# A change to a kernel

A Trainium2 kernel in raw Bass. Each change is traced through the code before it is run; then its result is given, and at the end why.

## The inputs

From the reference program:

~~~python
D_MODEL = 1024
BATCH = 1
SEQ = 256
DEPTH = 2
GRID_W = 64
CTX_LEN = 256
EPS = 1e-6
HEAD_DIM = 64
ATT_HEADS = D_MODEL // 128
ATT_KV_HEADS = ATT_HEADS // 4
ATT_GROUP = ATT_HEADS // ATT_KV_HEADS
WINDOW = 128
BLOCK = 128
ROPE_THETA = 10000.0
ATT_W = ATT_HEADS * HEAD_DIM
KV_W = ATT_KV_HEADS * HEAD_DIM
GLA_HEADS = D_MODEL // 256
GLA_DK = 64
GLA_DV = 64
GLA_LOWRANK = 16
GLA_TAU = 16.0
GLA_CHUNK = 64
GLA_KW = GLA_HEADS * GLA_DK
GLA_VW = GLA_HEADS * GLA_DV
CONV_CH = D_MODEL // 4
CONV_K = 3
MIX_W = ATT_W + GLA_VW + CONV_CH
IN_SIZES = (ATT_W, KV_W, KV_W, GLA_KW, GLA_KW, GLA_VW, GLA_VW, GLA_VW, GLA_LOWRANK, GLA_LOWRANK, CONV_CH, CONV_CH, CONV_CH)
IN_W = ATT_W + 2 * KV_W + 2 * GLA_KW + 3 * GLA_VW + 2 * GLA_LOWRANK + 3 * CONV_CH
D_FF = ((8 * D_MODEL // 3 + 127) // 128) * 128
N_EXPERTS = 8
TOP_K = 2
D_FF_EXPERT = D_FF // 2
N_DENSE = (DEPTH + 1) // 2
N_MOE = DEPTH // 2
kernel_name = 'hybrid_parallel_heads_dit_block'
F32 = jnp.float32
def setup_inputs(seed: int = 0) -> dict:
    key = jax.random.key(seed)
    ks = jax.random.split(key, 24)
    D = D_MODEL
    nrm = lambda k, shape, s: jax.random.normal(k, shape, F32) * s
    return {
        'x': nrm(ks[0], (BATCH, SEQ, D), 1.0),
        'c': nrm(ks[1], (BATCH, D), 1.0),
        'ctx': nrm(ks[2], (BATCH, CTX_LEN, D), 1.0),
        'c_ctx': nrm(ks[3], (D,), 1.0),
        'w_mod': nrm(ks[4], (DEPTH, D, 6 * D), 0.5 * D ** -0.5),
        'b_mod': nrm(ks[5], (DEPTH, 6 * D), 0.02),
        'norm1_g': 1.0 + nrm(ks[6], (DEPTH, D), 0.05),
        'norm2_g': 1.0 + nrm(ks[7], (DEPTH, D), 0.05),
        'w_in': nrm(ks[8], (DEPTH, D, IN_W), D ** -0.5),
        'w_out': nrm(ks[9], (DEPTH, MIX_W, D), MIX_W ** -0.5),
        'attn_sink': nrm(ks[10], (DEPTH, ATT_HEADS), 0.5),
        'gla_w2_f': nrm(ks[11], (DEPTH, GLA_LOWRANK, GLA_KW), GLA_LOWRANK ** -0.5),
        'gla_b_f': nrm(ks[12], (DEPTH, GLA_KW), 0.5),
        'gla_w2_b': nrm(ks[13], (DEPTH, GLA_LOWRANK, GLA_KW), GLA_LOWRANK ** -0.5),
        'gla_b_b': nrm(ks[14], (DEPTH, GLA_KW), 0.5),
        'gla_norm_g': 1.0 + nrm(ks[15], (DEPTH, GLA_DV), 0.05),
        'conv_w': nrm(ks[16], (DEPTH, CONV_K, CONV_CH), CONV_K ** -0.5),
        'ffn_w_gu': nrm(ks[17], (N_DENSE, D, 2 * D_FF), D ** -0.5),
        'ffn_w_down': nrm(ks[18], (N_DENSE, D_FF, D), D_FF ** -0.5),
        'router_w': nrm(ks[19], (N_MOE, D, N_EXPERTS), D ** -0.5),
        'expert_w_gu': nrm(ks[20], (N_MOE, N_EXPERTS, D, 2 * D_FF_EXPERT), D ** -0.5),
        'expert_w_down': nrm(ks[21], (N_MOE, N_EXPERTS, D_FF_EXPERT, D), D_FF_EXPERT ** -0.5),
        'final_norm_g': 1.0 + nrm(ks[22], (D,), 0.05),
    }
def setup_inputs(seed=0):
    import zlib
    import numpy as np
    out = dict(_drawn_inputs(seed))
    spreads = {}
    factors = {'attn_sink': 27.296, 'gla_norm_g': 3.801}
    for name, (base, spread) in spreads.items():
        noise = np.random.default_rng([zlib.crc32(name.encode()), seed]).standard_normal(out[name].shape)
        drawn = base * np.exp(spread * noise) if base else spread * noise
        out[name] = __import__('jax').numpy.asarray(drawn.astype(out[name].dtype))
    for name, factor in factors.items():
        out[name] = (out[name] * factor).astype(out[name].dtype)
    return out
~~~

## The kernel

This version passes the check below. Parts that the changes do not touch are left out, as marked.

~~~python
from contextlib import ExitStack
import numpy as np
import concourse.bass as bass
from concourse import mybir
F32 = mybir.dt.float32
F32R = mybir.dt.float32r
I32 = mybir.dt.int32
U32 = mybir.dt.uint32
ALU = mybir.AluOpType
ACT = mybir.ActivationFunctionType
AX = mybir.AxisListType
P = 128
D = 1024
# ... lines 14 to 16 left out
NTT = T // P
EPS = 1e-6
LAYERS = 2
HEADS, HD = 8, 64
AT = HEADS * HD // P
CH = 64
NCH = T // CH
GT = 2
# ... lines 25 to 29 left out
NE = 8
MODT = 6 * D // P
UNIT = KT * P
DUNIT = FJ * P
R = 5
# ... lines 35 to 39 left out
LA, LK, LQ, AK, SB, SC, SX, AQ = 0, 1, 3, 5, 6, 8, 10, 12
def build(nc, d, out):
    ctx = ExitStack()
    with ctx:
        def sb(name, shape, dt=F32, stack=ctx):
            return stack.enter_context(nc.sbuf_tensor(name, shape, dt))
# ... lines 46 to 55 left out
        gmask = sb("gmask", [P, 2, P], I32)
# ... lines 57 to 66 left out
        w2 = sb("w2", [CH, LAYERS, GT * P])
# ... lines 68 to 73 left out
        epsc = sb("epsc", [P, 1])
# ... lines 75 to 85 left out
        decay = sb("decay", [P, 2, GT * NCH])
        gss = sb("gss", [P, NTT * 8])
        logits = sb("logits", [P, 2, NE])
# ... lines 89 to 102 left out
        gtt = sb("gtt", [P, 2, GT, T])
        gqp = sb("gqp", [P, 2, GT, T])
        gqb = sb("gqb", [P, 2, GT, T])
        gkt = sb("gkt", [P, NTT, 2, GT * P])
        gb, gkp, gk = sq, xn, hf
# ... lines 108 to 129 left out
        before = sb("before", [P, P], F32, region)
# ... lines 131 to 136 left out
        part = ExitStack()
# ... lines 138 to 143 left out
        la = sb("la", [CH, T], F32, region)
        lk = sb("lk", [P, GT, T], F32, region)
# ... lines 146 to 151 left out
        vt = sb("vt", [P, NTT, 384], F32, region)
        gate = sb("gate", [P, NTT, 512], F32, region)
        part = ExitStack()
        state = sb("state", [P, 2, NCH + 1, GT * CH], F32, part)
        am = sb("am", [P, 2, 4 * P], F32, part)
        go = sb("go", [P, NTT, 512], F32, part)
# ... lines 158 to 166 left out
        gt2 = [gtf[:, 1, :, :], gtt[:, 1, :, :]]
        ps = ctx.enter_context(nc.psum_tensor("ps", [P, 8, 512], F32))
# ... lines 169 to 176 left out
        split_used = sem("split_used")
# ... lines 178 to 195 left out
        fm_out = sems("fm_out", LAYERS)
        cx_out = sems("cx_out", LAYERS)
        v_out = sems("v_out", LAYERS)
        g_out = sems("g_out", LAYERS)
        conv_out = sem("conv_out")
        z_done = sems("z_done", LAYERS)
        abs_done = sems("abs_done", LAYERS)
        sp_ready = sems("sp_ready", LAYERS)
        d_ready = sems("d_ready", LAYERS)
        e_ready = sems("e_ready", LAYERS)
        e_used = sems("e_used", LAYERS)
        kt_done = sems("kt_done", LAYERS)
        kt_out = sems("kt_out", LAYERS)
        dec_ready = sems("dec_ready", LAYERS)
        u_done = sems("u_done", LAYERS)
        st_ready = sems("st_ready", LAYERS)
        at_done = sems("at_done", LAYERS)
        am_ready = sems("am_ready", LAYERS)
        o_done = sems("o_done", LAYERS)
        o_out = sems("o_out", LAYERS)
        ss_ready = sems("ss_ready", LAYERS)
        grs_ready = sems("grs_ready", LAYERS)
        y_ready = sems("y_ready", LAYERS)
        yT_done = sems("yT_done", LAYERS)
# ... lines 220 to 230 left out
        rope_ready = sems("rope_ready", LAYERS)
# ... lines 232 to 234 left out
        zeroed = sems("zeroed", LAYERS)
        z_out = sem("z_out")
# ... lines 237 to 279 left out
        START_PAIRS, GLA_PAIRS = M0 // 2, [8, 16]
# ... lines 281 to 292 left out
        PAIR_GLA = [MODT // 2, MODT // 2 + GLA_PAIRS[0]]
# ... lines 294 to 451 left out
        def projected(eng, l):
            eng.wait_ge(split_used, V_PROJ[l] + PROJ)
# ... lines 454 to 459 left out
        def q_col(l):
            return CTX if l else 0
# ... lines 462 to 469 left out
        def gla_tiles(dr):
            return [0, 1, 2, 3] if dr == 0 else [1, 0, 3, 2]
        def gla_chunks(dr):
            return [0, 1] if dr == 0 else [1, 0]
        def gla_pairs(l, n):
            first = 0 if l == 0 else 1
            per = GLA_PAIRS[l] // (2 * NTT)
# ... lines 477 to 482 stand in the diff
                g, half = n // 2, n % 2
                if half:
                    mod_turns(g)
# ... lines 486 to 547 left out
            def projection(l):
                def fm(v, f):
# ... lines 550 to 553 left out
                    elif f >= 2:
                        pe.wait_ge(fm_out[l], f - 1 - (AQ - SX if f - 2 >= AQ else 0))
                    if f == LK:
                        pe.wait_ge(lo_ready, v)
                        two_tiles(v - 1, ps[:, 0, :], ps[:, 1, :], lambda k: hhi[:, k, :], lambda k: hlo[:, k, :],
                                  normed(2 * l))
# ... lines 560 to 565 stand in the diff
                    for kk in range(2):
                        k = 2 * i + kk
                        for t in range(t0, NTT):
                            o = ps[:, 2 + t, 0:n]
                            wh, wl = whi[:, s, kk * n:(kk + 1) * n], wlo[:, s, kk * n:(kk + 1) * n]
                            hh, hl = hhi[:, k, t * P:(t + 1) * P], hlo[:, k, t * P:(t + 1) * P]
# ... lines 572 to 575 left out
                for n, (kind, _l, m) in enumerate(PROJ_STAGE[l]):
                    v = V_PROJ[l] + n
# ... lines 578 to 591 stand in the diff
                                pe.wait_ge(modrow_out, PAIR_GLA[0] // 2)
                            turn_pairs(l, 0)
                        elif m > AQ:
                            pe.wait_ge(fm_out[l], m - 2)
                            turn_pairs(l, m - AQ)
                    elif kind == "tv":
# ... lines 598 to 604 stand in the diff
            def turn_pairs(l, j):
                if j >= 2:
                    pe.wait_ge(rope_ready[l], j - 1)
                src = aq[:, j - 1, CTX:T] if j else ak[:, CTX:T]
                nc.tensor.matmul(ps[:, 6 + j % 2, 0:LAT], rot[:, :], src, start=True, stop=True
# ... lines 610 to 702 stand in the diff
                def scores(i):
                    t, j = todo[i]
                    if i >= 2:
                        pe.wait_ge(p_ready[l], 2 * (i - 1))
                    for kv in range(2):
                        rows = slice(HD * kv, HD * (kv + 1))
                        nc.tensor.matmul(ps[:, 2 * (i % 2) + kv, 0:keys(t) * P], aq[rows, j, t * P:(t + 1) * P],
                                         ak[rows, 0:keys(t) * P], start=True, stop=True).then_inc(s_done[l], 1)
# ... lines 711 to 914 left out
        def _(act):
            done = [0]
            def then(ins):
                done[0] += 1
                ins.then_inc(act_order, 1)
                act.wait_ge(act_order, done[0])
# ... lines 921 to 925 left out
            def mod_rows(n):
                if n % 2:
                    g = n // 2
                    act.wait_ge(mod_used, n + 1)
                    if g >= 2:
                        act.wait_ge(modT_done, g - 1)
                    nc.scalar.activation(modrow[:, g % 2, :], ps[:, 7, :], ACT.Copy).then_inc(modrow_out, 1)
# ... lines 933 to 967 left out
            def projection(l):
                c0 = q_col(l)
                for n, (kind, _l, f) in enumerate(PROJ_STAGE[l]):
                    v = V_PROJ[l] + n
                    if kind == "fm" and not SX <= f < AQ:
# ... lines 973 to 988 left out
                        nc.scalar.activation(dst, src, ACT.Copy).then_inc(fm_out[l], 1)
                    if kind == "tg" and f == 3:
                        act.wait_ge(split_used, v + 1)
                        for t in gla_reads(l):
                            nc.scalar.activation(gate[:, t, :], ps[:, 2 + t, :], ACT.Silu).then_inc(g_out[l], 1)
                        nc.scalar.preload_act_table_set("natural_log_exp_and_others")
# ... lines 995 to 1007 stand in the diff
                    nc.scalar.activation(gt1[dr][:, p, :], ps[:, 2 + 2 * dr + p, :], ACT.Abs,
                                         bias=gla_b[:, l, dr, p:p + 1]).then_inc(abs_done[l], 1)
            def softplus(l, dr):
                act.wait_ge(abs_done[l], GT * (dr + 1))
                then(nc.scalar.activation(gt1[dr], gt1[dr], ACT.Exp, scale=-1.0))
                nc.scalar.activation(gt1[dr], gt1[dr], ACT.Ln, bias=1.0).then_inc(sp_ready[l], 1)
            def key_exp(l, dr):
                act.wait_ge(d_ready[l], 2 * dr + 1)
                if dr:
                    act.wait_ge(kt_done[l], GT)
                nc.scalar.activation(gk[:, :, :], gt2[dr], ACT.Exp, scale=1.0 / TAU).then_inc(e_ready[l], 1)
                last = 0 if dr else CH - 1
                nc.scalar.activation(decay[:, dr, :],
                                     gb[:, :, :].rearrange("p g (c n) -> p (g c) n", n=CH)[:, :, last],
                                     ACT.Exp, scale=1.0 / TAU).then_inc(dec_ready[l], 1)
            def ref_exps(l, dr):
                act.wait_ge(d_ready[l], 2 * dr + 2)
                nc.scalar.activation(gt1[dr], gt2[dr], ACT.Exp, scale=1.0 / TAU).then_inc(e_ready[l], 1)
                act.wait_ge(e_ready[l], 4 * dr + 2)
                nc.scalar.activation(gt2[dr], gt2[dr], ACT.Exp, scale=-1.0 / TAU).then_inc(e_ready[l], 1)
            def query_exp(l, dr):
# ... lines 1029 to 1040 stand in the diff
                            act.wait_ge(u_done[l], NTT)
                        for c in range(2):
                            rows = slice(c * CH, (c + 1) * CH)
                            ins = nc.scalar.activation(gkt[rows, :, c, p * P:(p + 1) * P],
# ... lines 1045 to 1071 stand in the diff
                    nc.scalar.activation(hhi[:, AT + f, c0:T], ps[:, 4 + f, c0:T], ACT.Copy,
                                         scale=gla_g[:, l:l + 1]).then_inc(mixhi[l], 1)
                act.wait_ge(conv_out, 2 * l + 2)
# ... lines 1075 to 1235 left out
        def _(pool):
# ... lines 1237 to 1251 left out
            def experts():
# ... lines 1253 to 1266 left out
                for t in range(2):
                    for w in range(2):
                        nc.gpsimd.indirect_dma_start(back[:, t, w, :], None, y_rows[:, :],
                                                     bass.IndirectOffsetOnAxis(slot_at[:, t, w:w + 1], 0)
                                                     ).then_inc(back_in, 16)
            def zeros(l):
                projected(pool, l)
                for n in range(2):
                    rows = slice(CH * (1 - n), CH * (2 - n))
# ... lines 1276 to 1281 stand in the diff
                    router=router)):
# ... lines 1283 to 1292 stand in the diff
            pool.wait_ge(zeroed[1], 2)
            nc.gpsimd.dma_start(y_rows[NE * P:2 * NE * P, :].rearrange("(p a) n -> p a n", p=P),
                                back[:, 0, 0:1, :].broadcast_to([P, NE, D])).then_inc(y_zeroed, 16)
            norm_add(3)
            experts()
        @block.vector
        def _(dve):
            V = nc.vector
            done = [0]
            def then(ins):
                done[0] += 1
                ins.then_inc(dve_order, 1)
                dve.wait_ge(dve_order, done[0])
# ... lines 1306 to 1318 left out
            def mod_step(n):
                if n % 2:
                    mods_in(n // 2)
# ... lines 1322 to 1338 left out
            def projection(l):
                c0 = q_col(l)
                for n, (kind, _l, f) in enumerate(PROJ_STAGE[l]):
# ... lines 1342 to 1360 left out
                    if kind == "fm" and f > AQ:
                        rope(l, f - AQ - 1)
                    if kind == "fm" and AQ <= f < AQ + 2:
                        conv(l, f - AQ)
# ... lines 1365 to 1376 stand in the diff
                turned = rs[:, n % 2 * LAT:(n % 2 + 1) * LAT]
                dve.wait_ge(rot_done[l], n + 1)
                V.tensor_tensor(turned, ps[:, 6 + n % 2, 0:LAT], sin[:, :], ALU.mult)
                then(V.tensor_tensor(dst, dst, cos[:, :], ALU.mult))
                V.tensor_tensor(dst, dst, turned, ALU.add).then_inc(rope_ready[l], 1)
            def chunks(x):
                return x.rearrange("p g (c n) -> p (g c) n", n=CH)
            def logits_min(l, dr):
                for p in range(GT):
                    dve.wait_ge(abs_done[l], 2 * dr + p + 1)
                    ins = V.tensor_scalar(gt2[dr][:, p, :], ps[:, 2 + 2 * dr + p, :], gla_b[:, l, dr, p:p + 1], 0.0,
                                          ALU.add, ALU.min)
                    if p == GT - 1 and dr:
                        ins.then_inc(z_out, 1)
# ... lines 1391 to 1399 stand in the diff
                    if dr == 0:
                        o, m, x = gb[:, p, :], reset[:, :], gt2[dr][:, p, :]
                    else:
                        o, m, x = gb[:, p, ::-1], reset[:, :], gt2[dr][:, p, ::-1]
                    then(V.tensor_tensor_scan(o, m, x, 0.0, ALU.mult, ALU.add))
                last = 0 if dr else CH - 1
# ... lines 1406 to 1418 stand in the diff
            def queries(l, dr, dst):
                c0 = q_col(l)
                for n in range(2):
                    rows = slice(CH * n, CH * (n + 1))
                    ins = V.scalar_tensor_tensor(dst[rows, n, :, c0:T], gt1[dr][rows, :, c0:T], HD ** -0.5,
                                                 lq[rows, :, c0:T], ALU.mult, ALU.mult)
                ins.then_inc(e_used[l], 1)
            def conv(l, g):
# ... lines 1427 to 1431 left out
                then(V.scalar_tensor_tensor(y, cx[:, g, s0:2, 0:LAT], conv_w[:, l, 0, g:g + 1], y,
                                            ALU.mult, ALU.add))
                then(V.scalar_tensor_tensor(y, cx[:, g, s0:2, 2:LAT + 2], conv_w[:, l, 2, g:g + 1], y,
# ... lines 1435 to 1510 stand in the diff
                def mixed(f):
                    dve.wait_ge(mixhi[l], f + 1)
                    if f < GT:
                        ins = V.scalar_tensor_tensor(hlo[:, AT + f, c0:T], ps[:, 4 + f, c0:T], gla_g[:, l:l + 1],
# ... lines 1515 to 1769 left out
    gmask = np.stack([same & (s <= t), same & (s >= t)], 1).astype(np.int32)
# ... lines 1771 to 1792 left out
    fm, tv, tg, wo, w2 = [], [], [], [], []
# ... lines 1794 to 1796 left out
        la = np.concatenate([w[:, 2048:2064], z, w[:, 2064:2080], z, np.zeros((D, 64), w.dtype)], 1)
# ... lines 1798 to 1841 left out
~~~

## The check

Each version is built for the chip and then run in the instruction-level simulator with its race detector on. The run must end, and the outputs must be finite and agree with the reference within bounds. A version can fail by a data race, a semaphore race, a deadlock, NaN or inf, wrong values, a read of memory that it has not written, or a refusal by the build. The simulator fills memory that was never written with NaN and refuses most reads of bytes that still belong to an earlier tile. The race detector takes semaphore waits and drains, with what follows from them, as order. Queue order serves between TensorE's matmuls and transposes, except in the row-tile case below; on another engine it does not order a compute instruction's write after an earlier compute instruction's read, whatever the distance. It also counts as data races, when nothing orders them, two engines on one PSUM bank and 32-partition quadrant, reads included; two matmuls from different row tiles of one tiling mode into one bank and quadrant; and two Pool instructions in which different Q7 cores both read or both write the same 16 partitions, the cores being counted from each operand's start partition. A wait on an engine's compute instruction covers its earlier compute instructions. Most reads of SBUF or PSUM bytes last written under another tensor's name are refused, padding included.

## Change 1, to the kernel above

~~~diff
--- before.py
+++ after.py
@@ -477,6 +477,22 @@
             return [] if n < first else range(0 if n == first else n * per, (n + 1) * per)
         def gla_reads(l):
             return range(2 if l else 0, NTT)
+        def gla_steps():
+            return [(dr, step, t) for dr in range(2) for step, t in enumerate(gla_tiles(dr))]
+        def read_steps(l):
+            return [n for n, (dr, step, t) in enumerate(gla_steps()) if t in gla_reads(l)]
+        def last_tiles(l):
+            return [t for t in gla_tiles(1) if t in gla_reads(l)]
+        def norms_at(l, step):
+            if l == 0:
+                return [[], [0], [1, 2], [3]][step]
+            return [[], [0], [], [1]][step]
+        def norm_cols(l, g):
+            n = len(gla_reads(l))
+            if g == 0:
+                return slice(0, 4 * n)
+            c = 4 * (NTT + last_tiles(l)[g - 1] - gla_reads(l)[0])
+            return slice(c, c + 4)
         @block.tensor
         def _(pe):
             def mod_pair(n):
@@ -560,6 +576,10 @@
                     else:
                         fm_tile(v, ps[:, f % 2, c0:T], lambda k: hhi[:, k, c0:T], lambda k: hlo[:, k, c0:T],
                                 KT).then_inc(split_used, 1)
+                def logits(l, dr):
+                    for p in range(GT):
+                        nc.tensor.matmul(ps[:, 2 + 2 * dr + p, :], w2[32 * dr:32 * dr + 32, l, p * P:(p + 1) * P],
+                                         la[32 * dr:32 * dr + 32, :], start=True, stop=True).then_inc(z_done[l], 1)
                 def tm(v, i, n, t0):
                     pe.wait_ge(lo_ready, v + 1)
                     s = v % H
@@ -578,14 +598,12 @@
                     if kind == "fm":
                         if m != LA:
                             fm(v, m)
+                        if m == SB:
+                            pe.wait_ge(v_out[l], NTT)
+                            logits(l, 0)
                         if m == AQ:
                             pe.wait_ge(g_out[l], len(list(gla_reads(l))))
-                            for dr in range(2):
-                                for p in range(GT):
-                                    nc.tensor.matmul(ps[:, 2 + 2 * dr + p, :],
-                                                     w2[32 * dr:32 * dr + 32, l, p * P:(p + 1) * P],
-                                                     la[32 * dr:32 * dr + 32, :], start=True, stop=True
-                                                     ).then_inc(z_done[l], 1)
+                            logits(l, 1)
                             if l == 0:
                                 mod_turns(PAIR_GLA[0] // 2 - 1)
                                 pe.wait_ge(mod_out, PAIR_GLA[0] // 2 - 1)
@@ -598,7 +616,7 @@
                         tm(v, m, 384, 0)
                     else:
                         if m == 0:
-                            pe.wait_ge(v_out[l], NTT)
+                            pe.wait_ge(d_ready[l], 1)
                         tm(v, m, 512, 2 if l else 0)
                     if l == 0 and n in PROJ_PAIR:
                         mod_pair(PROJ_PAIR[n])
@@ -610,93 +628,106 @@
                                  ).then_inc(rot_done[l], 1)
             def gla(l):
                 reads = list(gla_reads(l))
-                n_u = n_at = n_o = 0
-                pe.wait_ge(fm_out[l], 14)
-                turn_pairs(l, AT)
-                for dr in range(2):
-                    if dr == 0:
-                        pe.wait_ge(fm_out[l], 14)
+                todo, rd = gla_steps(), read_steps(l)
+                issued = [0]
+                def keys_turned(dr):
                     if dr:
                         pe.wait_ge(mod_out, turned[0])
+                        pe.wait_ge(st_ready[l], 2 * NTT)
                     pe.wait_ge(e_used[l], 4 * dr + 1)
-                    if dr:
-                        pe.wait_ge(st_ready[l], 2 * NTT)
                     for p in range(GT):
                         for t in range(NTT):
                             mm = nc.tensor.transpose(ps[:, 4 * dr + p, t * P:(t + 1) * P], gk[:, p, t * P:(t + 1) * P],
                                                      ident[:, :])
                         mm.then_inc(kt_done[l], 1)
-                    pe.wait_ge(kt_out[l], GT * (dr + 1))
-                    if dr == 0:
+                def updates(n):
+                    t = todo[n][2]
+                    if n % NTT == 0:
+                        pe.wait_ge(kt_out[l], GT * (n // NTT + 1))
+                    if n == 0:
                         pe.wait_ge(zeroed[l], 1)
                         if l == 0:
                             pe.wait_ge(mod_out, MODT // 4 - 1)
-                    for step, t in enumerate(gla_tiles(dr)):
-                        if n_u == 0:
-                            pe.wait_ge(rope_ready[l], AT + 1)
-                        if n_u == 1:
-                            pe.wait_ge(z_out, l + 1)
-                        if n_u >= 2:
-                            pe.wait_ge(st_ready[l], 2 * (n_u - 1))
-                        for c in range(2):
-                            for h in range(4):
-                                p, hh = h // 2, h % 2
-                                mm = nc.tensor.matmul(
-                                    ps[CH * hh:CH * hh + CH, (6, 4)[n_u % 2], (2 * c + p) * CH:(2 * c + p + 1) * CH],
-                                    gkt[:, t, c, h * CH:(h + 1) * CH], vt[:, t, P + h * CH:P + (h + 1) * CH],
-                                    start=True, stop=True)
-                        mm.then_inc(u_done[l], 1)
-                        n_u += 1
-                        if t not in reads:
-                            for k in gla_pairs(l, n_u - 1):
-                                mod_pair(PAIR_GLA[l] + k)
-                            continue
-                        pe.wait_ge(e_used[l], 4 * dr + 3)
-                        if n_at >= 2:
-                            pe.wait_ge(am_ready[l], n_at - 1)
-                        for p in range(GT):
-                            mm = nc.tensor.matmul(ps[:, n_at % 2, 2 * p * P:2 * (p + 1) * P],
-                                                  gkp[:, p, t * P:(t + 1) * P], gqp[:, :, p, t * P:(t + 1) * P],
-                                                  start=True, stop=True)
-                        mm.then_inc(at_done[l], 1)
-                        n_at += 1
-                        if n_u == 1:
-                            pe.wait_ge(z_out, l + 1)
-                        for k in gla_pairs(l, n_u - 1):
-                            mod_pair(PAIR_GLA[l] + k)
-                        pe.wait_ge(am_ready[l], n_at)
-                        pe.wait_ge(e_used[l], 4 * dr + 4)
-                        pe.wait_ge(st_ready[l], 8 * dr + 2 * step + 1)
-                        if n_o >= 2:
-                            pe.wait_ge(o_out[l], n_o - 1)
-                        bank = 2 + n_o % 2
+                        pe.wait_ge(rope_ready[l], AT + 1)
+                    if n == 1:
+                        pe.wait_ge(z_out, l + 1)
+                    if n >= 2:
+                        pe.wait_ge(st_ready[l], 2 * (n - 1))
+                    for c in range(2):
                         for h in range(4):
-                            pv0 = P + h // 2 * P
-                            nc.tensor.matmul(ps[:, bank, h * P:(h + 1) * P], am[:, dr, h * P:(h + 1) * P],
-                                             vt[:, t, pv0:pv0 + P], start=(h == 0), stop=False,
-                                             skip_group_check=True)
-                        for ci, c in enumerate(gla_chunks(dr)):
-                            for h in range(4):
-                                p, hh = h // 2, h % 2
-                                o0 = h * P + hh * CH
-                                mm = nc.tensor.matmul(
-                                    ps[CH * c:CH * c + CH, bank, o0:o0 + CH],
-                                    gqb[:, hh, p, t * P + CH * c:t * P + CH * c + CH],
-                                    state[:, dr, 2 * step + ci, p * CH:(p + 1) * CH],
-                                    start=False, stop=(ci == 1), skip_group_check=True)
-                        mm.then_inc(o_done[l], 1)
-                        n_o += 1
+                            p, hh = h // 2, h % 2
+                            mm = nc.tensor.matmul(
+                                ps[CH * hh:CH * hh + CH, (6, 4)[n % 2], (2 * c + p) * CH:(2 * c + p + 1) * CH],
+                                gkt[:, t, c, h * CH:(h + 1) * CH], vt[:, t, P + h * CH:P + (h + 1) * CH],
+                                start=True, stop=True)
+                    mm.then_inc(u_done[l], 1)
+                def scores(m):
+                    dr, step, t = todo[rd[m]]
+                    pe.wait_ge(e_used[l], 4 * dr + 3)
+                    if m >= 2:
+                        pe.wait_ge(am_ready[l], m - 1)
+                    for p in range(GT):
+                        mm = nc.tensor.matmul(ps[:, m % 2, 2 * p * P:2 * (p + 1) * P],
+                                              gkp[:, p, t * P:(t + 1) * P], gqp[:, :, p, t * P:(t + 1) * P],
+                                              start=True, stop=True)
+                    mm.then_inc(at_done[l], 1)
+                    issued[0] = m + 1
+                def outputs(m):
+                    dr, step, t = todo[rd[m]]
+                    pe.wait_ge(am_ready[l], m + 1)
+                    pe.wait_ge(e_used[l], 4 * dr + 4)
+                    pe.wait_ge(st_ready[l], 8 * dr + 2 * step + 1)
+                    if m >= 2:
+                        pe.wait_ge(o_out[l], m - 1)
+                    bank = 2 + m % 2
+                    for h in range(4):
+                        pv0 = P + h // 2 * P
+                        nc.tensor.matmul(ps[:, bank, h * P:(h + 1) * P], am[:, dr, h * P:(h + 1) * P],
+                                         vt[:, t, pv0:pv0 + P], start=(h == 0), stop=False,
+                                         skip_group_check=True)
+                    for ci, c in enumerate(gla_chunks(dr)):
+                        for h in range(4):
+                            p, hh = h // 2, h % 2
+                            o0 = h * P + hh * CH
+                            mm = nc.tensor.matmul(
+                                ps[CH * c:CH * c + CH, bank, o0:o0 + CH],
+                                gqb[:, hh, p, t * P + CH * c:t * P + CH * c + CH],
+                                state[:, dr, 2 * step + ci, p * CH:(p + 1) * CH],
+                                start=False, stop=(ci == 1), skip_group_check=True)
+                    mm.then_inc(o_done[l], 1)
+                pe.wait_ge(fm_out[l], 14)
+                turn_pairs(l, AT)
+                keys_turned(0)
+                for n, (dr, step, t) in enumerate(todo):
+                    m = rd.index(n) if n in rd else None
+                    if m is not None and issued[0] == m and n == 0:
+                        pe.wait_ge(kt_out[l], GT)
+                        scores(m)
+                    updates(n)
+                    if n == NTT - 1:
+                        keys_turned(1)
+                    if m is not None:
+                        if issued[0] == m:
+                            scores(m)
+                        if m + 1 < len(rd) and todo[rd[m + 1]][0] == dr:
+                            scores(m + 1)
+                        outputs(m)
+                    if n == 0:
+                        pe.wait_ge(z_out, l + 1)
+                    for k in gla_pairs(l, n):
+                        mod_pair(PAIR_GLA[l] + k)
                 mod_turns((PAIR_GLA[l] + GLA_PAIRS[l]) // 2)
-                pe.wait_ge(o_out[l], n_o)
-                pe.wait_ge(y_ready[l], 1)
                 pe.wait_ge(mod_out, turned[0])
                 pe.wait_ge(st_ready[l], 4 * NTT)
-                for f in range(GT):
-                    for n, t in enumerate(reads):
+                for k, t in enumerate(last_tiles(l)):
+                    n = reads.index(t)
+                    pe.wait_ge(y_ready[l], k + 1)
+                    for f in range(GT):
                         mm = nc.tensor.transpose(ps[:, 4 + f, t * P:(t + 1) * P],
                                                  gb[:, n // 2, (n % 2) * 256 + f * P:(n % 2) * 256 + (f + 1) * P],
                                                  ident[:, :])
-                    mm.then_inc(yT_done[l], 1)
+                        if k == len(reads) - 1:
+                            mm.then_inc(yT_done[l], 1)
             def attention(l):
                 todo = steps(l)
                 pe.wait_ge(rope_ready[l], AT + 1)
@@ -995,13 +1026,15 @@
                     if l == 0 and n in PROJ_PAIR:
                         mod_rows(PROJ_PAIR[n])
                     hi(v + H)
-                    if kind == "fm" and f == AQ + 1:
+                    if kind == "fm" and f == SB + 1:
                         logits_abs(l, 0)
+                        nc.scalar.preload_act_table_set("natural_log_exp_and_others")
                         softplus(l, 0)
-                    if kind == "fm" and f == AQ + 2:
+                    if kind == "fm" and f == SC:
                         key_exp(l, 0)
-                    if kind == "fm" and f == AQ + 3:
+                    if kind == "fm" and f == SC + 1:
                         ref_exps(l, 0)
+                        nc.scalar.preload_act_table_set("silu_and_others")
             def logits_abs(l, dr):
                 for p in range(GT):
                     act.wait_ge(z_done[l], 2 * dr + p + 1)
@@ -1029,12 +1062,8 @@
                 act.wait_ge(e_used[l], 4 * dr + 3)
                 nc.scalar.activation(gt1[dr], gb[:, :, :], ACT.Exp, scale=1.0 / TAU).then_inc(e_ready[l], 1)
             def gla(l):
-                reads = list(gla_reads(l))
-                n_o = 0
-                for dr in range(2):
-                    if dr == 0:
-                        projected(act, l)
-                        logits_abs(l, 1)
+                todo, rd = gla_steps(), read_steps(l)
+                def keys_out(dr):
                     for p in range(GT):
                         act.wait_ge(kt_done[l], 2 * dr + p + 1)
                         if dr and p == 0:
@@ -1045,27 +1074,38 @@
                                                        ps[rows, 4 * dr + p, :].rearrange("p (t n) -> p t n", t=NTT),
                                                        ACT.Copy)
                         ins.then_inc(kt_out[l], 1)
-                    query_exp(l, dr)
-                    if dr == 0:
-                        softplus(l, 1)
-                    for step, t in enumerate(gla_tiles(dr)):
-                        for k in gla_pairs(l, NTT * dr + step):
-                            mod_rows(PAIR_GLA[l] + k)
-                        if t in reads:
-                            act.wait_ge(o_done[l], n_o + 1)
-                            nc.scalar.activation(
-                                go[:, t, 256 * dr:256 * dr + 256].rearrange("p (g b n) -> p g b n", b=2, n=CH),
-                                ps[:, 2 + n_o % 2, :].rearrange("p (g b n) -> p g b n", g=2, n=CH)[:, :, ::3, :],
-                                ACT.Copy).then_inc(o_out[l], 1)
-                            n_o += 1
-                        if dr == 0 and step == 1:
-                            key_exp(l, 1)
-                        if dr == 0 and step == 2:
-                            ref_exps(l, 1)
-                act.wait_ge(ss_ready[l], 2)
-                n8 = 8 * len(reads)
-                then(nc.scalar.activation(gss[:, 0:n8], gss[:, 0:n8], ACT.Ln, bias=epsc[:, 0:1], scale=1.0 / CH))
-                nc.scalar.activation(gss[:, 0:n8], gss[:, 0:n8], ACT.Exp, scale=-0.5).then_inc(grs_ready[l], 1)
+                def head_norms(g):
+                    c = norm_cols(l, g)
+                    act.wait_ge(ss_ready[l], g + 1)
+                    then(nc.scalar.activation(gss[:, c], gss[:, c], ACT.Ln, bias=epsc[:, 0:1], scale=1.0 / CH))
+                    nc.scalar.activation(gss[:, c], gss[:, c], ACT.Exp, scale=-0.5).then_inc(grs_ready[l], 1)
+                projected(act, l)
+                keys_out(0)
+                query_exp(l, 0)
+                logits_abs(l, 1)
+                softplus(l, 1)
+                for n, (dr, step, t) in enumerate(todo):
+                    if n == NTT - 1:
+                        keys_out(1)
+                    if n in rd:
+                        m = rd.index(n)
+                        act.wait_ge(o_done[l], m + 1)
+                        nc.scalar.activation(
+                            go[:, t, 256 * dr:256 * dr + 256].rearrange("p (g b n) -> p g b n", b=2, n=CH),
+                            ps[:, 2 + m % 2, :].rearrange("p (g b n) -> p g b n", g=2, n=CH)[:, :, ::3, :],
+                            ACT.Copy).then_inc(o_out[l], 1)
+                    for k in gla_pairs(l, n):
+                        mod_rows(PAIR_GLA[l] + k)
+                    if n == 1:
+                        key_exp(l, 1)
+                    if n == 2:
+                        ref_exps(l, 1)
+                    if n == NTT - 1:
+                        query_exp(l, 1)
+                    if n >= NTT:
+                        for g in norms_at(l, step):
+                            head_norms(g)
+                head_norms(len(last_tiles(l)))
                 c0 = q_col(l)
                 act.wait_ge(yT_done[l], GT)
                 for f in range(GT):
@@ -1276,6 +1316,12 @@
                     for buf in (gqp[rows, n, :, :], gqb[rows, n, :, :], gkt[rows, :, n, :]):
                         ins = nc.gpsimd.memset(buf, 0.0)
                 ins.then_inc(zeroed[l], 1)
+            def later_keys(l):
+                pool.wait_ge(e_ready[l], 5)
+                nc.gpsimd.tensor_tensor(gk[:, :, :], gk[:, :, :], lk[:, :, :], ALU.mult).then_inc(e_used[l], 1)
+                pool.wait_ge(at_done[l], len(gla_reads(l)))
+                pool.wait_ge(e_ready[l], 7)
+                nc.gpsimd.tensor_tensor(gkp[:, :, :], gt2[1], lk[:, :, :], ALU.mult).then_inc(e_used[l], 1)
             for name, dst in CONSTS(locals_=dict(
                     rot=rot, cos=cos, sin=sin, amask=amask, gmask=gmask, reset=reset, iota=iota, b_mod=b_mod,
                     norm_g=norm_g, final_g=final_g, sink=sink, w2=w2, gla_b=gla_b, gla_g=gla_g, conv_w=conv_w,
@@ -1283,10 +1329,12 @@
                 pool.dma_start(dst[:], d[name]).then_inc(const_in, 16)
             norm_add(0)
             zeros(0)
+            later_keys(0)
             norm_add(1)
             ffn(0, 2)
             norm_add(2)
             zeros(1)
+            later_keys(1)
             pool.wait_ge(mixlo[1], 4)
             pool.wait_ge(alo_ready[1], len(att_tiles(1)))
             nc.gpsimd.memset(back[:, 0, 0, :], 0.0).then_inc(zeroed[1], 1)
@@ -1365,12 +1413,13 @@
                     if kind == "fm" and f == AQ:
                         then(V.memset(am[:, :, :], 0.0))
                         then(V.memset(state[:, :, 0, :], 0.0))
-                    if kind == "fm" and f == AQ + 1:
+                    if kind == "fm" and f == SB + 1:
                         logits_min(l, 0)
-                        log_decay(l, 0)
-                    if kind == "fm" and f == AQ + 2:
+                        decay_sum(l, 0)
+                        decay_scan(l, 0)
+                    if kind == "fm" and f == SC:
                         decayed_keys(l, 0)
-                    if kind == "fm" and f == AQ + 3:
+                    if kind == "fm" and f == SC + 1:
                         ref_keys(l, 0)
             def rope(l, n):
                 dst = aq[:, n - 1, CTX:T] if n else ak[:, CTX:T]
@@ -1391,9 +1440,10 @@
                         dve.wait_ge(z_out, l + 1)
                     else:
                         then(ins)
-            def log_decay(l, dr):
+            def decay_sum(l, dr):
                 dve.wait_ge(sp_ready[l], dr + 1)
                 then(V.tensor_tensor(gt2[dr], gt2[dr], gt1[dr], ALU.subtract))
+            def decay_scan(l, dr):
                 if dr:
                     dve.wait_ge(dec_ready[l], 1)
                 for p in range(GT):
@@ -1406,13 +1456,16 @@
                 gbc = chunks(gb[:, :, :])
                 V.tensor_tensor(chunks(gt2[dr]), gbc[:, :, last:last + 1].broadcast_to([P, GT * NCH, CH]), gbc,
                                 ALU.subtract).then_inc(d_ready[l], 1)
-            def decayed_keys(l, dr):
+            def ref_decay(l, dr):
                 dve.wait_ge(e_ready[l], 4 * dr + 1)
-                V.tensor_tensor(gk[:, :, :], gk[:, :, :], lk[:, :, :], ALU.mult).then_inc(e_used[l], 1)
                 ref = CH // 2 if dr == 0 else CH - 1 - CH // 2
                 gbc = chunks(gb[:, :, :])
                 V.tensor_tensor(chunks(gt2[dr]), gbc, gbc[:, :, ref:ref + 1].broadcast_to([P, GT * NCH, CH]),
                                 ALU.subtract).then_inc(d_ready[l], 1)
+            def decayed_keys(l, dr):
+                dve.wait_ge(e_ready[l], 4 * dr + 1)
+                V.tensor_tensor(gk[:, :, :], gk[:, :, :], lk[:, :, :], ALU.mult).then_inc(e_used[l], 1)
+                ref_decay(l, dr)
             def ref_keys(l, dr):
                 dve.wait_ge(e_ready[l], 4 * dr + 3)
                 V.tensor_tensor(gkp[:, :, :], gt2[dr], lk[:, :, :], ALU.mult).then_inc(e_used[l], 1)
@@ -1435,76 +1488,104 @@
                                             ALU.mult, ALU.add))
                 V.tensor_tensor(s_b[:, g, c0:T], s_c[:, g, c0:T], s_b[:, g, c0:T], ALU.mult
                                 ).then_inc(conv_out, 1)
-            def outputs_gated(l, dr):
-                reads = list(gla_reads(l))
-                n = len(reads)
-                dve.wait_ge(o_out[l], n * (dr + 1))
-                o = go[:, reads[0]:NTT, 256 * dr:256 * (dr + 1)]
-                sqv = gtt[:, 0, :, :].rearrange("p g t -> p (g t)")[:, 0:256 * n].rearrange("p (t n) -> p t n", t=n)
+            def squares(l, g):
+                n = len(gla_reads(l))
+                t0 = gla_reads(l)[0]
+                if g == 0:
+                    dve.wait_ge(o_out[l], n)
+                    o, gt = go[:, t0:NTT, 0:256], gate[:, t0:NTT, 0:256]
+                    sqv = gtt[:, 0, :, :].rearrange("p g t -> p (g t)")[:, 0:256 * n].rearrange("p (t n) -> p t n", t=n)
+                    sums, sqh = gss[:, norm_cols(l, g)].rearrange("p (t h) -> p t h", h=4), sqv.rearrange(
+                        "p t (h n) -> p t h n", n=CH)
+                else:
+                    t = last_tiles(l)[g - 1]
+                    dve.wait_ge(o_out[l], n + g)
+                    o, gt = go[:, t, 256:512], gate[:, t, 256:512]
+                    sqv = gtt[:, 0, 0, 0:256]
+                    sums, sqh = gss[:, norm_cols(l, g)], sqv.rearrange("p (h n) -> p h n", n=CH)
                 then(V.tensor_tensor(sqv, o, o, ALU.mult))
-                V.tensor_reduce(gss[:, 0:8 * n].rearrange("p (t d h) -> p t d h", d=2, h=4)[:, :, dr, :],
-                                sqv.rearrange("p t (h n) -> p t h n", n=CH), AX.X, ALU.add).then_inc(ss_ready[l], 1)
-                then(V.tensor_tensor(o, o, gate[:, reads[0]:NTT, 256 * dr:256 * (dr + 1)], ALU.mult))
+                V.tensor_reduce(sums, sqh, AX.X, ALU.add).then_inc(ss_ready[l], 1)
+                then(V.tensor_tensor(o, o, gt, ALU.mult))
+            def normed_heads(l, g):
+                n = len(gla_reads(l))
+                t0 = gla_reads(l)[0]
+                dve.wait_ge(grs_ready[l], g + 1)
+                if g == 0:
+                    o, by = go[:, t0:NTT, 0:256].rearrange("p t (h n) -> p t h n", n=CH), gss[:, norm_cols(l, g)].rearrange(
+                        "p (t h o) -> p t h o", h=4, o=1).broadcast_to([P, n, 4, CH])
+                    then(V.tensor_tensor(o, o, by, ALU.mult))
+                else:
+                    t = last_tiles(l)[g - 1]
+                    o = go[:, t, 256:512].rearrange("p (h n) -> p h n", n=CH)
+                    by = gss[:, norm_cols(l, g)].rearrange("p (h o) -> p h o", o=1).broadcast_to([P, 4, CH])
+                    then(V.tensor_tensor(o, o, by, ALU.mult))
+                    y = gb[:, (t - t0) // 2, (t - t0) % 2 * 256:(t - t0) % 2 * 256 + 256]
+                    V.tensor_tensor(y, go[:, t, 0:256], go[:, t, 256:512], ALU.add).then_inc(y_ready[l], 1)
             def gla(l):
                 reads = list(gla_reads(l))
-                c0 = q_col(l)
-                n_at = 0
-                for dr in range(2):
-                    if dr == 0:
-                        projected(dve, l)
-                    else:
-                        ref_keys(l, dr)
+                todo, rd = gla_steps(), read_steps(l)
+                def masked(m):
+                    dr = todo[rd[m]][0]
+                    dve.wait_ge(at_done[l], m + 1)
+                    if m and todo[rd[m - 1]][0] == dr:
+                        dve.wait_ge(o_done[l], m)
+                    V.copy_predicated(am[:, dr, :].rearrange("p (h n) -> p h n", n=P),
+                                      gmask[:, dr:dr + 1, :].broadcast_to([P, 4, P]),
+                                      ps[:, m % 2, :].rearrange("p (h n) -> p h n", n=P)
+                                      ).then_inc(am_ready[l], 1)
+                def states(n):
+                    dr, step, t = todo[n]
+                    if step == 0:
+                        dve.wait_ge(dec_ready[l], dr + 1)
+                    dve.wait_ge(u_done[l], n + 1)
+                    for ci, c in enumerate(gla_chunks(dr)):
+                        for p in range(GT):
+                            col = p * NCH + 2 * t + c
+                            ins = V.scalar_tensor_tensor(
+                                state[:, dr, 2 * step + ci + 1, p * CH:(p + 1) * CH],
+                                state[:, dr, 2 * step + ci, p * CH:(p + 1) * CH],
+                                decay[:, dr, col:col + 1],
+                                ps[:, (6, 4)[n % 2], (2 * c + p) * CH:(2 * c + p + 1) * CH],
+                                ALU.mult, ALU.add)
+                        ins.then_inc(st_ready[l], 1)
+                        dve.wait_ge(st_ready[l], 2 * n + ci + 1)
+                projected(dve, l)
+                queries(l, 0, gqp)
+                rope(l, AT - 1)
+                rope(l, AT)
+                dve.wait_ge(e_ready[l], 4)
+                queries(l, 0, gqb)
+                for n, (dr, step, t) in enumerate(todo):
+                    if n == NTT:
+                        dve.wait_ge(e_used[l], 6)
+                        dve.wait_ge(at_done[l], len(reads))
+                        queries(l, 1, gqp)
+                        dve.wait_ge(e_ready[l], 8)
                         dve.wait_ge(o_done[l], len(reads))
-                    queries(l, dr, gqp)
-                    if dr == 0:
-                        rope(l, AT - 1)
-                        rope(l, AT)
+                        queries(l, 1, gqb)
+                    if n in rd:
+                        masked(rd.index(n))
+                    states(n)
+                    if n == 0:
                         logits_min(l, 1)
-                    dve.wait_ge(e_ready[l], 4 * dr + 4)
-                    queries(l, dr, gqb)
-                    dve.wait_ge(dec_ready[l], dr + 1)
-                    for step, t in enumerate(gla_tiles(dr)):
-                        n_u = NTT * dr + step
-                        if t in reads:
-                            dve.wait_ge(at_done[l], n_at + 1)
-                            if n_at:
-                                dve.wait_ge(o_done[l], n_at)
-                            V.copy_predicated(am[:, dr, :].rearrange("p (h n) -> p h n", n=P),
-                                              gmask[:, dr:dr + 1, :].broadcast_to([P, 4, P]),
-                                              ps[:, n_at % 2, :].rearrange("p (h n) -> p h n", n=P)
-                                              ).then_inc(am_ready[l], 1)
-                            n_at += 1
-                        dve.wait_ge(u_done[l], n_u + 1)
-                        for ci, c in enumerate(gla_chunks(dr)):
-                            for p in range(GT):
-                                col = p * NCH + 2 * t + c
-                                ins = V.scalar_tensor_tensor(
-                                    state[:, dr, 2 * step + ci + 1, p * CH:(p + 1) * CH],
-                                    state[:, dr, 2 * step + ci, p * CH:(p + 1) * CH],
-                                    decay[:, dr, col:col + 1],
-                                    ps[:, (6, 4)[n_u % 2], (2 * c + p) * CH:(2 * c + p + 1) * CH],
-                                    ALU.mult, ALU.add)
-                            ins.then_inc(st_ready[l], 1)
-                            dve.wait_ge(st_ready[l], 2 * n_u + ci + 1)
-                        for k in gla_pairs(l, n_u):
-                            mod_step(PAIR_GLA[l] + k)
-                        if dr == 0 and step == 0:
-                            log_decay(l, 1)
-                        if dr == 0 and step == 2:
-                            decayed_keys(l, 1)
-                        if dr == 1 and step == 1:
-                            outputs_gated(l, 0)
-                outputs_gated(l, 1)
-                n = len(reads)
-                t0 = reads[0]
-                o4 = go[:, t0:NTT, :]
+                    for k in gla_pairs(l, n):
+                        mod_step(PAIR_GLA[l] + k)
+                    if n == 0:
+                        decay_sum(l, 1)
+                    if n == 1:
+                        decay_scan(l, 1)
+                    if n == 2:
+                        ref_decay(l, 1)
+                    if n >= NTT:
+                        for g in [[], [], [0], norms_at(l, 2)][step]:
+                            normed_heads(l, g)
+                        for g in norms_at(l, step):
+                            squares(l, g)
+                last = len(last_tiles(l))
+                squares(l, last)
                 mods_in((PAIR_GLA[l] + GLA_PAIRS[l]) // 2)
-                dve.wait_ge(grs_ready[l], 1)
-                oh = o4.rearrange("p t (h n) -> p (t h) n", n=CH)
-                then(V.tensor_tensor(oh, oh, gss[:, 0:8 * n].rearrange("p (h o) -> p h o", o=1
-                                                                       ).broadcast_to([P, 8 * n, CH]), ALU.mult))
-                yv = gb[:, 0:n // 2, :].rearrange("p g (t n) -> p (g t) n", n=256)
-                V.tensor_tensor(yv, o4[:, :, 0:256], o4[:, :, 256:512], ALU.add).then_inc(y_ready[l], 1)
+                for g in range(last - 1, last + 1):
+                    normed_heads(l, g)
             def attention(l):
                 todo = steps(l)
                 c0 = q_col(l)
~~~

### Trace

1. Diff, in order.
- Helpers `gla_steps`, `read_steps`, `last_tiles`, `norms_at`, `norm_cols`: schedule lists and columns of `gss`.
- PE `logits`: dr 0 moves to stage SB (banks 2, 3), dr 1 stays at AQ (banks 4, 5). The first `tg` now waits `d_ready` 1.
- PE `gla`: split into `keys_turned` (banks 0, 1 for dr 0; 4, 5 for dr 1), `updates` (banks 6, 4), `scores` (0, 1), `outputs` (2, 3). `keys_turned(1)` runs at n = 3. Final transposes (4, 5) go per tile.
- ACT: earlier softplus and exps, `keys_out(1)` at n = 3, `head_norms` per group.
- Pool: `later_keys` writes `gk` and `gkp`, increments `e_used`.
- DVE: `decay_sum`/`decay_scan`/`ref_decay` split, `squares`, `normed_heads`, reordered `gla`.

2. Step lists. dr 0 visits tiles 0, 1, 2, 3 and dr 1 visits 1, 0, 3, 2. Layer 0 reads all, so rd = 0..7. Layer 1 reads tiles 2 and 3, so rd = [2, 3, 6, 7].

3. Is the early dr 0 logits write safe in banks 2, 3? PE waits `v_out` NTT, so the value copies are out. In layer 0 the next writer is the first `tg` stage, after `d_ready` 1. DVE raises that after `logits_min(l, 0)`, which waited `abs_done`. Both readers are covered. The stage order and aliases of `gtf` are left out.

4. Can `e_used` be met by the wrong increment, now that Pool raises it too? DVE gives 1, 2, 3, 4. Pool's first waits `e_ready` 5, from ACT `key_exp(l, 1)`, which waits `d_ready` 3. DVE raises `d_ready` 3 in `decay_scan` at n = 1, behind `queries(l, 0, gqb)` (count 4), and a wait covers earlier instructions. Pool gives 5, 6, and DVE waits `e_used` 6 before 7 and 8. The counts are ordered.

5. Pool operands: `gk`, `lk`, `gkp`, `gt2[1]` are all in SBUF, so legal for GpSimd. `gk` is overwritten by `key_exp` only after `kt_done` GT. `gkp` is rewritten after `at_done` reaches 4 (layer 0) or 2 (layer 1), all dr 0 scores. DVE's `queries(l, 1, gqp)` waits the same count, and `gqb` waits `o_done`. No unordered access there.

6. Deadlock at the turn, layer 0. At n = 2 PE issues scores(3), giving `at_done` 4. ACT at n = 2 gives `e_ready` 7, so Pool reaches `e_used` 6. At n = 3 PE issues updates(3); DVE raises `st_ready` 8; PE turns the keys; ACT runs `keys_out(1)`, then waits `o_done` 4. `outputs(3)` needs `am_ready` 4 and `o_out` 2, both available. DVE at n = 4 raises `e_used` 7, and ACT's `query_exp` gives `e_ready` 8. Every wait is met.

7. Norm groups, layer 0: squares(0) at step 1 waits `o_out` 4; groups 1, 2 at step 2 need 5, 6; group 3 needs 7; group 4 needs 8. ACT follows 0; 1, 2; 3; 4. `normed_heads` takes 0, then 1, 2, then 3, 4. In layer 1 groups 0, 1, 2 need `o_out` 2, 3, 4. Columns reach 4*(4+3)+4 = 32 of `gss`'s 32. The reuse of `gtt[:, 0, ...]` follows waits on later DVE instructions. The `gb` writes come after `e_ready` 8. These places hold.

8. Waits that went with the removed block. Before, `pe.wait_ge(kt_out[l], GT * (dr + 1))` stood directly behind the key transposes, so nothing PE issued later could touch banks 4, 5 before ACT had copied them. Now the `kt_out` 4 wait stands in `updates(4)`. Between `keys_turned(1)` at n = 3 and it, PE issues `scores(m)` if due, `outputs(m)` (m = 3 in layer 0) and `mod_pair(PAIR_GLA[l] + k)` for `gla_pairs(l, 3)`.

9. What does that `mod_pair` do? MODT = 48, so PAIR_GLA[0] = 24 and per = 8 // 8 = 1; at n = 3 the pair is 27. 27 is odd, so `mod_turns(13)` is called. Layer 1: per = 2, pairs 38 and 39, with 39 calling `mod_turns(19)`. Both layers issue a modulation transpose in the open window.

10. Which bank does it write? The body of `mod_turns` is left out, but the printed waits constrain it. Raw rows are in bank 7, read by ACT into `modrow`. `pe.wait_ge(mod_out, turned[0])` guards `keys_turned(1)` and the final transposes, both on banks 4, 5. The `z_out` wait before the first pair guards the same banks' dr 1 logits. Inside the loop, updates to bank 6 (even n) and bank 4 (odd n) carry no per-step `mod_out` wait, which would collide with DVE's mod reads if the turns lived there. Bank 5 is the one that fits all of these.

11. Is there another wait ordering ACT's bank 5 read before `mod_turns(13)`? Its source is group 12, whose row comes from `mod_rows(25)` at n = 1, ahead of `keys_out(1)`. Group 13 cannot be its source, as pair 27 is not yet issued. `outputs(3)` waits `am_ready` 4, `e_used` 4, `st_ready` 7 and `o_out` 2. The last is the n = 1 copy, also ahead of `keys_out(1)`. So PE can reach bank 5 while ACT's `ps[rows, 4 * dr + p, :]` with p = 1 is unread or being read. `mod_out` counts only DVE's side.

12. Does the ACT queue close it by chance? `keys_out(1)` increments `kt_out` after the p = 1 copies, and nobody waits for it until `updates(4)`. PE's matmuls run on without it. DVE's `mod_step(27)` would also read the turned rows in that bank beside ACT. The Trainium skill's PSUM page says any two of TensorE, ScalarE and VectorE on one bank and quadrant collide, reads included.

13. Final transposes: bank 4's last update is read before `st_ready` 16, bank 5's turns are waited by `mod_out`, and `y_ready` k+1 covers each tile. The column ranges are disjoint and `yT_done` rises only on the last tile. This holds.

14. Weighing: counts, deadlock order, norm groups and Pool's writes close. The remaining fault is the window after `keys_turned(1)`, where `mod_turns` can enter bank 5 before `kt_out` 4. Its bank is inferred from the printed waits, which leaves some doubt. The expected first failure is an unordered PE write against ACT's PSUM read in layer 0 at n = 3.

Verdict before the run: it fails with a data race (chance of passing: 36 in 100).

### Result

The version failed with a data race.

~~~text
RaceCondition: Single-core race (core 0)
READ(gqp) without proper synchronization with prior op WRITE(gqp) which is Pool instruction #28, but this READ is only synchronized with Pool instructions through #27.
Prior Instruction I-8012 :  PL Memset wait:S[split_used]>=24 out=[dt.float32@gqp_set+131072:[[2048, 64], [1, 1024]]] mode=Const constant=0 
Current Instruction I-1850 :  PE Matmult wait:S[e_used0]>=3 out=[dt.float32@ps_set:[[4096, 128], [1, 256]]] in=[dt.float32@gqp_set:[[2048, 128], [1024, 2], [1, 128]], dt.float32@xn_set:[[1024, 128], [1, 128]]] start_tensor_calc=True stop_tensor_calc=True tile_size=(128, 128) tile_position=(0, 0) 
~~~

## Trying a fix

The message says that PE Matmult I-1850, whose own wait is `e_used0` >= 3, reads `gqp` without order behind Pool Memset I-8012, Pool instruction #28; the read is synchronized only through #27. The memset is in `zeros(0)`; `zeroed[0]` reports it. The change issues `scores(0)` at n = 0 ahead of `updates(0)`, which alone holds `pe.wait_ge(zeroed[l], 1)`. `e_used` 3 covers DVE's halves of `gqp`, not Pool's. The old loop waited `zeroed` before any scores. A repair can put that wait before the early scores; layer 1 starts them at n = 2, behind `updates(0)`. The same slip stands after `keys_turned(1)`: `kt_out` 4 is awaited only in `updates(4)`, while the pairs at n = 3 call `mod_turns`, likely on bank 5 which ACT still reads. A wait before those pairs mends it.

~~~diff
--- before.py
+++ after.py
@@ -703,4 +703,5 @@
                     if m is not None and issued[0] == m and n == 0:
                         pe.wait_ge(kt_out[l], GT)
+                        pe.wait_ge(zeroed[l], 1)
                         scores(m)
                     updates(n)
@@ -715,4 +716,6 @@
                     if n == 0:
                         pe.wait_ge(z_out, l + 1)
+                    if n == NTT - 1:
+                        pe.wait_ge(kt_out[l], GT * 2)
                     for k in gla_pairs(l, n):
                         mod_pair(PAIR_GLA[l] + k)
~~~

`zeroed` rises on Pool's last memset and so covers all three buffers before the first scores. Pool needs only the projection for it, so no cycle arises. For the second wait, ACT runs `keys_out(1)` before it waits for `o_done` of n = 3, and needs only `kt_done` and `u_done` 4, both already issued, so `kt_out` 4 arrives. The remaining risk is a further race in the reordered schedule, through aliases or left-out `mod_turns` lines, that the first one hid. Chance of passing: 70 in 100.

The patched version passed the check.

The run confirms that waiting for `zeroed` before the early scores orders this read; the patched version was not run on a chip. The patch cures that fault and keeps the change. It holds `scores(0)` for the `gqb` and `gkt` memsets too, which those scores do not read. The `kt_out` wait at n = 3 was not tested alone, and its need rests on a guess at `mod_turns`, whose body is left out.

## Why change 1 failed

A wait for a count serves every instruction that PE issues behind it, and none ahead of it. By the check's rule, only semaphore waits, drains and what follows from them order a Pool write before a PE read. Before the change, the loop took its `zeroed` wait ahead of all steps, so the order of updates and scores inside a step did not matter to that wait. A chip could be harmed: the Trainium skill's architecture page says that engines run in parallel and synchronize only through semaphores, so the matmul may read values not yet zeroed. This was not run on a chip.

The trace in hindsight. The outcome was foreseen, but by a wrong cause: the trace let bank 5 decide in steps 8 to 12, while the message names `gqp`. Step 14's "Pool's writes close" is false, and so is its "The remaining fault is the window after `keys_turned(1)`": a fault comes earlier, at n = 0. Step 8 followed only the `kt_out` wait of the removed block, and no step followed `zeroed`. Steps 10 and 11 rest on the left-out body of `mod_turns`, and the runs do not settle that doubt: the failing run reported only `gqp`, and the patched version, which closes the window with a `kt_out` wait, was not run without it.

To carry over. When a block is split into functions and one is hoisted ahead of another, list every wait that once preceded both, and check for each buffer the hoisted call reads or writes, zero fills included, that a wait ahead of the call still orders it behind the earlier writers, and its writes behind the earlier readers too.
